# A change to a kernel

A Trainium2 kernel in Tile for eight cores. Each change is traced through the code before it is run; then its result is given, and at the end why.

## The inputs

From the reference program:

~~~python
D_MODEL = 1024
BATCH = 1
SEQ = 1024
DEPTH = 1
N_MIXERS = 2
CHUNK = 64
NORM_EPS = 1e-6
ML_HEADS = 4
ML_QK_DIM = D_MODEL // (2 * ML_HEADS)
ML_V_DIM = D_MODEL // ML_HEADS
ML_QK_WIDTH = ML_HEADS * ML_QK_DIM
ML_V_WIDTH = ML_HEADS * ML_V_DIM
ML_PROJ = 2 * ML_QK_WIDTH + 2 * ML_V_WIDTH + 2 * ML_HEADS
ML_GATE_CAP = 15.0
GDN_K_HEADS = 8
GDN_V_HEADS = 16
GDN_HEAD_DIM = 128
GDN_KEY_WIDTH = GDN_K_HEADS * GDN_HEAD_DIM
GDN_VAL_WIDTH = GDN_V_HEADS * GDN_HEAD_DIM
GDN_CONV_DIM = 2 * GDN_KEY_WIDTH + GDN_VAL_WIDTH
GDN_CONV_WIDTH = 4
GDN_PROJ = GDN_CONV_DIM + GDN_VAL_WIDTH + 2 * GDN_V_HEADS
D_FF = ((8 * D_MODEL + 3 * 256 - 1) // (3 * 256)) * 256
N_ML_LAYERS = (DEPTH + N_MIXERS - 1) // N_MIXERS
N_GDN_LAYERS = DEPTH // N_MIXERS
kernel_name = 'hybrid_mlstm_gdn_adaln_block'
_drawn_inputs = setup_float32
def setup_float32(seed: int = 0) -> dict:
    key = jax.random.key(0)
    ks = jax.random.split(key, 20)
    f32 = jnp.float32
    def nrm(k, shape, scale):
        return jax.random.normal(k, shape, f32) * scale
    x = nrm(ks[0], (BATCH, SEQ, D_MODEL), 1.0)
    c = nrm(ks[1], (BATCH, D_MODEL), 1.0)
    ada_w = nrm(ks[2], (DEPTH, D_MODEL, 6 * D_MODEL), 0.5 * D_MODEL ** -0.5)
    ada_b = nrm(ks[3], (DEPTH, 6 * D_MODEL), 0.02)
    ml_w_in = nrm(ks[4], (N_ML_LAYERS, D_MODEL, ML_PROJ), D_MODEL ** -0.5)
    i_bias = nrm(ks[5], (N_ML_LAYERS, ML_HEADS), 0.1)
    f_bias = jnp.linspace(3.0, 6.0, ML_HEADS, dtype=f32)[None, :] + nrm(ks[6], (N_ML_LAYERS, ML_HEADS), 0.1)
    ml_b_if = jnp.concatenate([i_bias, f_bias], axis=-1)
    ml_norm_w = 1.0 + nrm(ks[7], (N_ML_LAYERS, ML_V_WIDTH), 0.02)
    ml_w_out = nrm(ks[8], (N_ML_LAYERS, ML_V_WIDTH, D_MODEL), ML_V_WIDTH ** -0.5)
    gdn_w_in = nrm(ks[9], (N_GDN_LAYERS, D_MODEL, GDN_PROJ), D_MODEL ** -0.5)
    gdn_conv_w = nrm(ks[10], (N_GDN_LAYERS, GDN_CONV_WIDTH, GDN_CONV_DIM), GDN_CONV_WIDTH ** -0.5)
    gdn_a_log = jnp.log(jax.random.uniform(ks[11], (N_GDN_LAYERS, GDN_V_HEADS), f32, 1.0, 16.0))
    dt = jnp.exp(jax.random.uniform(ks[12], (N_GDN_LAYERS, GDN_V_HEADS), f32,
                                    math.log(1e-3), math.log(1e-1)))
    gdn_dt_bias = dt + jnp.log(-jnp.expm1(-dt))
    gdn_norm_w = 1.0 + nrm(ks[13], (N_GDN_LAYERS, GDN_HEAD_DIM), 0.02)
    gdn_w_out = nrm(ks[14], (N_GDN_LAYERS, GDN_VAL_WIDTH, D_MODEL), GDN_VAL_WIDTH ** -0.5)
    ffn_w_gate_up = nrm(ks[15], (DEPTH, D_MODEL, 2 * D_FF), D_MODEL ** -0.5)
    ffn_w_down = nrm(ks[16], (DEPTH, D_FF, D_MODEL), D_FF ** -0.5)
    final_norm_w = 1.0 + nrm(ks[17], (D_MODEL,), 0.02)
    return {'x': x, 'c': c, 'ada_w': ada_w, 'ada_b': ada_b,
            'ml_w_in': ml_w_in, 'ml_b_if': ml_b_if, 'ml_norm_w': ml_norm_w, 'ml_w_out': ml_w_out,
            'gdn_w_in': gdn_w_in, 'gdn_conv_w': gdn_conv_w, 'gdn_a_log': gdn_a_log,
            'gdn_dt_bias': gdn_dt_bias, 'gdn_norm_w': gdn_norm_w, 'gdn_w_out': gdn_w_out,
            'ffn_w_gate_up': ffn_w_gate_up, 'ffn_w_down': ffn_w_down, 'final_norm_w': final_norm_w}
def setup_float32(seed=0):
    import zlib
    import numpy as np
    out = dict(_drawn_inputs(seed))
    spreads = {}
    factors = {}
    for name, (base, spread) in spreads.items():
        noise = np.random.default_rng([zlib.crc32(name.encode()), seed]).standard_normal(out[name].shape)
        drawn = base * np.exp(spread * noise) if base else spread * noise
        out[name] = jnp.asarray(drawn.astype(out[name].dtype))
    for name, factor in factors.items():
        out[name] = (out[name] * factor).astype(out[name].dtype)
    return out
def setup_inputs():
    return {k: jnp.asarray(v).astype(jnp.bfloat16) for k, v in setup_float32(0).items()}
~~~

## The kernel

This version passes the check below.

~~~python
import concourse.bass as bass
import concourse.tile as tile
from concourse import mybir
from concourse.libnrt import PhysicalAddress, get_dma_mask_from_physical, logical_to_physical_core_id
from concourse.masks import make_identity, make_upper_triangular
from concourse.kernels.custom_comms.mesh import tile_mesh_allgather_device, tile_mesh_alltoall_device
from concourse.kernels.custom_comms.operand import DstId, remote_transfer
AF = mybir.ActivationFunctionType
OP = mybir.AluOpType
F32 = mybir.dt.float32
BF = mybir.dt.bfloat16
AX = mybir.AxisListType
ALL = ("core_a", "core_b", "hbm")
GROUPS = [list(range(8))]
P = 128
KT = 8
EPS = 1e-6
FF = 2816
FH = FF // 2
NJ = FH // P
OC = ((0, 320), (320, 640), (640, 896), (896, 1024))
EARLY = ("ada", "wqk", "mine", "wv", "wo", "M", "cmg", "mi", "qT", "kT", "Ed", "v_sb", "zeros", "xn", "wg", "kw", "F", "qs")
def input_shard_spec():
    return {
        "ada_w": (None, ALL, None),
        "c": (None, ALL),
        "x": (None, ALL, None),
    }
def route(arm, rank):
    lg = arm.logical % 128
    src = arm.pa.phys
    dst = logical_to_physical_core_id(lg - lg % 8 + rank, arm.node_id_4 & 1, trn_type="TRN2")
    pa = PhysicalAddress.from_phys(dst)
    mask = get_dma_mask_from_physical(src, dst)
    return DstId(rid=pa.rid, pnc=pa.pnc), mask
def after(tc, ins, other, sync=True):
    cls = mybir.DependencyClass.Sync if sync else mybir.DependencyClass.NoSync
    tc.add_manual_dep(ins.ins, other.ins.name, mybir.DependencyInfo(cls, mybir.DependencyReason.DATA),
                      reason="order")
class Ordered:
    def __init__(self, tc, eng):
        self.tc, self.eng, self.ordered, self.last = tc, eng, False, None
    def _run(self, ins):
        if self.ordered and self.last is not None:
            after(self.tc, ins, self.last, sync=False)
        self.last = ins
        return ins
    def __getattr__(self, name):
        fn = getattr(self.eng, name)
        return lambda *a, **k: self._run(fn(*a, **k))
class Scalar(Ordered):
    def __init__(self, tc):
        super().__init__(tc, tc.nc.scalar)
        self.load, self.since = None, []
    def table(self, name):
        load = self.eng.preload_act_table_set(name)
        for one in self.since:
            after(self.tc, load, one, sync=False)
        if self.load is not None:
            after(self.tc, load, self.load, sync=False)
        self.load, self.since = load, []
    def _run(self, ins):
        after(self.tc, ins, self.load, sync=False)
        self.since.append(ins)
        return super()._run(ins)
class Loads:
    def __init__(self, tc):
        self.tc, self.last = tc, None
    def __call__(self, out, in_, hold=None):
        ins = self.tc.nc.sync.dma_start(out, in_)
        if self.last is not None:
            after(self.tc, ins, self.last, sync=False)
        if hold is not None:
            after(self.tc, ins, hold)
        self.last = ins
        return ins
def kernel(tc, ins, outs):
    nc = tc.nc
    out = outs[0]
    x = ins["x"][0]
    act = Scalar(tc)
    ve = Ordered(tc, nc.vector)
    pe = Ordered(tc, nc.tensor)
    load = Loads(tc)
    w_in = ins["ml_w_in"][0].rearrange("(k p) n -> p k n", p=P)
    with tc.tile_pool(name="const", bufs=1) as const, \
         tc.tile_pool(name="work", bufs=2) as work, \
         tc.psum_pool(name="psa", bufs=4) as psa, \
         tc.psum_pool(name="psw", bufs=4) as psw:
        early_cm = tc.tile_pool(name="early", bufs=1)
        early = early_cm.__enter__()
        def T_(shape, dt, name, pool=None):
            return (pool or (early if name in EARLY or name[:2] in ("pt", "hT", "E_") else const)).tile(
                shape, dt, name=name)
        ccol = T_([P, 1], BF, "ccol")
        nc.scalar.dma_start(ccol[:], ins["c"].rearrange("o p -> p o"))
        xown = T_([P, 1024], BF, "xown")
        load(xown[:], x)
        ada = T_([P, 6144], BF, "ada")
        load(ada[:, 0:2048], ins["ada_w"][0][:, 0:2048])
        wo = T_([P, KT, 1024], BF, "wo")
        pid = nc.sync.partition_id()
        hd = pid // 2
        fh = (pid % 2) * FH
        adab = T_([56, P], BF, "adab")
        load(adab[0:48, :], ins["ada_b"][0].rearrange("(c p) -> c p", p=P))
        load(adab[48:56, :], ins["ml_norm_w"][0].rearrange("(c p) -> c p", p=P))
        wg = T_([P, KT, 8], BF, "wg")
        load(wg[:], w_in[:, :, 3072:3080])
        bif = T_([P, 8], BF, "bif")
        load(bif[:], ins["ml_b_if"][:].partition_broadcast(P))
        wqk = T_([P, KT, P], BF, "wqk")
        wv = T_([P, KT, P], BF, "wv")
        load(wqk[:], w_in[:, :, bass.ds(hd * 128 + (pid % 2) * 512, 128)])
        idb = T_([P, P], BF, "idb")
        make_identity(nc, idb[:])
        act.table("natural_log_exp_and_others")
        epsc = T_([P, 1], F32, "epsc")
        ve.memset(epsc[:], EPS)
        def rsqrt(o, i, bias=0.0):
            act.activation(o, i, AF.Ln, bias=bias)
            act.activation(o, o, AF.Exp, scale=-0.5)
        mhalf = T_([P, 4], F32, "mhalf")
        nc.gpsimd.memset(mhalf[:], -0.5)
        def pool_rsqrt(o):
            nc.gpsimd.tensor_tensor(o, o, mhalf[:, 0:o.free_size()], OP.pow)
        cc_ = T_([P, 1], F32, "cc_")
        ve.tensor_scalar(cc_[:], ccol[:], -1.0, 80.0, OP.mult, OP.min)
        ce = T_([P, 1], F32, "ce")
        act.activation(ce[:], cc_[:], AF.Exp)
        ve.tensor_scalar(ce[:], ce[:], 1.0, None, OP.add)
        ve.reciprocal(ce[:], ce[:])
        cact = T_([P, 1], BF, "cact")
        ve.tensor_tensor(cact[:], ccol[:], ce[:], OP.mult)
        ve.ordered = pe.ordered = True
        bps = psa.tile([P, 56], BF, name="bps", tag="a")
        pe.transpose(bps[:], adab[:], idb[:56, :56])
        b8 = T_([P, 48], F32, "b8")
        ve.tensor_scalar(b8[:], bps[:, 0:48], 0.125, None, OP.mult)
        for lo in (8, 32):
            ve.tensor_scalar(b8[:, lo:lo + 8], b8[:, lo:lo + 8], 0.125, None, OP.add)
        nwh = T_([P, 8], F32, "nwh")
        ve.tensor_scalar(nwh[:], bps[:, 48:56], 0.5, None, OP.mult)
        sq = work.tile([P, 1024], BF, name="sq")
        r1 = T_([P, 1], F32, "r1")
        act.activation(sq[:], xown[:], AF.Square, scale=1.0 / 32.0, accum_out=r1[:])
        rsqrt(r1[:], r1[:], epsc[:])
        xn = T_([P, 1024], BF, "xn")
        ve.tensor_scalar(xn[:], xown[:], r1[:], None, OP.mult)
        def mod_part(lo, hi):
            n = hi - lo
            mps = psa.tile([P, n], F32, name=f"mps{lo}", tag="a")
            for q in range(n):
                pe.matmul(mps[:, q:q + 1], ada[:, (lo + q) * P:(lo + q + 1) * P], cact[:],
                                 start=True, stop=True)
            mp = T_([P, n], F32, f"mp{lo}")
            return mp, ve.tensor_tensor(mp[:], mps[:], b8[:, lo:hi], OP.add)
        def mod_sum(mall, lo, hi):
            ms = T_([P, hi - lo], F32, f"ms{lo}")
            ve.tensor_reduce(ms[:], mall[:].rearrange("p r f -> p f r"), AX.X, OP.add)
            return ms
        mp1, mp1_done = mod_part(0, 16)
        mall1 = T_([P, 8, 16], F32, "mall1")
        tile_mesh_allgather_device(tc, mall1[:], mp1[:], "R p f -> S p R f", replica_groups=GROUPS)
        load(wv[:], w_in[:, :, bass.ds(pid * 128 + 1024, 128)], mp1_done)
        def warm(n, src):
            junk = psa.tile([P, 256], F32, name="junk", tag="a")
            for _ in range(n):
                pe.matmul(junk[:, 0:src.free_size()], idb[:], src, start=True, stop=True)
        warm(3, xown[:, 0:256])
        tps = [psa.tile([P, 4, P], BF, name=f"tp{c}", tag="a") for c in range(2)]
        for q in range(KT):
            k = (0, 2, 1, 3)[q // 2] * 2 + q % 2
            pe.transpose(tps[k // 2 % 2][:, k // 4 * 2 + k % 2, :], xn[:, k * P:(k + 1) * P], idb[:])
        warm(8, xn[:, 0:256])
        ms1 = mod_sum(mall1, 0, 16)
        sh1 = ms1[:, 0:8]
        sc1 = ms1[:, 8:16]
        hc = [T_([P, 2, P], BF, f"hc{c}") for c in range(4)]
        hT = [T_([P, 8, 2, P], BF, f"hT{c}") for c in range(4)]
        for c in range(4):
            for k2 in range(2):
                k = 2 * c + k2
                if c % 2 == 0:
                    ve.tensor_scalar(hc[c][:, k2, :], tps[0][:, c + k2, :], sc1[:, k:k + 1], sh1[:, k:k + 1],
                                            OP.mult, OP.add)
                else:
                    act.activation(hc[c][:, k2, :], tps[1][:, c - 1 + k2, :], AF.Identity, bias=sh1[:, k:k + 1],
                                   scale=sc1[:, k:k + 1])
        triu = T_([P, P], F32, "triu")
        make_upper_triangular(nc, triu[:])
        onesf = T_([P, P], F32, "onesf")
        ve.memset(onesf[:], 1.0)
        mg = T_([P, 8, 3], F32, "mg")
        ga = T_([P, 8, 3], F32, "ga")
        with tc.collective(replica_groups=GROUPS, shared_outs=[t[:] for t in hT] + [ga[:]], sems=5,
                           stream="pieces") as cc:
            def piece(c):
                inc = cc.remote_dma_broadcast_einops(hT[c][:].rearrange("p r k t -> p r (k t)"),
                                                     hc[c][:].rearrange("p k t -> p (k t)"),
                                                     remote_sem=cc.sems[c], repeat="R p f -> S p R f")
                cc.wait_inc(cc.sems[c], inc, acquire=[hT[c][:]])
            for c in range(3):
                piece(c)
            mp_ = [psw.tile([P, 512], F32, name="mp_", tag="w") for _ in range(2)]
            def project(ks):
                for k in ks:
                    for hf in range(2):
                        pe.matmul(mp_[hf][:], wqk[:, k, :], hT[k // 2][:, 4 * hf:4 * hf + 4, k % 2, :],
                                  start=(k == 0), stop=(k == KT - 1))
            gp = psa.tile([P, 8], F32, name="gp", tag="a")
            for k in range(KT):
                pe.matmul(gp[:], hc[k // 2][:, k % 2, :], wg[:, k, :], start=(k == 0), stop=(k == KT - 1))
            warm(10, xn[:, 0:256])
            z = T_([P, 8], F32, "z")
            ve.tensor_tensor(z[:], gp[:], bif[:], OP.add)
            ve.tensor_scalar(z[:], z[:], 2.0 / 15.0, 80.0, OP.mult, OP.min)
            act.activation(z[:], z[:], AF.Exp)
            ve.tensor_scalar(z[:], z[:], 1.0, None, OP.add)
            ve.reciprocal(z[:], z[:])
            ve.tensor_scalar(z[:], z[:], -30.0, 15.0, OP.mult, OP.add)
            L = T_([P, 4], F32, "L")
            act.activation(L[:], z[:, 4:8], AF.Exp, scale=-1.0)
            act.activation(L[:], L[:], AF.Ln, bias=1.0)
            lp = psa.tile([P, 2, 4], F32, name="lp", tag="a")
            pe.matmul(lp[:, 0, :], triu[:], L[:], start=True, stop=True)
            pe.matmul(lp[:, 1, :], onesf[:], L[:], start=True, stop=True)
            mgv = mg[:].rearrange("p (h i) c -> p h i c", i=2)
            ve.tensor_tensor(mgv[:, :, :, 0], z[:, 0:4].unsqueeze(2).to_broadcast([P, 4, 2]),
                             lp[:, 0, :].unsqueeze(2).to_broadcast([P, 4, 2]), OP.add)
            for q in range(2):
                mg_done = ve.tensor_copy(mgv[:, :, :, q + 1], lp[:, q, :].unsqueeze(2).to_broadcast([P, 4, 2]))
            load(wo[:, 0:2, :], w_in[:, 0:2, 2048:3072], mg_done)
            load(ada[:, 2048:4096], ins["ada_w"][0][:, 2048:4096])
            ig = cc.remote_dma_broadcast_einops(ga[:], mg[:], remote_sem=cc.sems[4], rearrange="R p S t -> S p R t")
            cc.wait_inc(cc.sems[4], ig, acquire=[ga[:]])
            piece(3)
            sent = nc.cur_bb.bb.instructions
            last_piece = [i for i in sent if "RemoteDMABroadcast" in type(i).__name__][-1]
        act.ordered = True
        zeros = T_([P, 512], F32, "zeros")
        nc.gpsimd.memset(zeros[:], 0.0)
        off = T_([P, 9], F32, "off")
        ve.memset(off[:, 0:1], 0.0)
        ve.tensor_tensor_scan(off[:, 1:9], zeros[:, 0:8], ga[:, :, 2], 0.0, OP.add, OP.add)
        gcol = T_([P, 8], F32, "gcol")
        gcol_done = ve.tensor_tensor(gcol[:], ga[:, :, 0], off[:, 0:8], OP.add)
        em = T_([P, 8], F32, "em")
        ve.tensor_tensor(em[:], ga[:, :, 1], off[:, 0:8], OP.add)
        cmask = T_([P, P], F32, "cmask")
        nc.gpsimd.memset(cmask[:], 0.0)
        nc.gpsimd.affine_select(out=cmask[:], in_=cmask[:], compare_op=OP.is_ge, fill=1e30,
                                base=0, pattern=[[1, P]], channel_multiplier=-1)
        idf = T_([P, P], F32, "idf")
        make_identity(nc, idf[:])
        cmg = T_([P, 8, P], F32, "cmg")
        for hf in range(2):
            nc.gpsimd.tensor_tensor(cmg[:, 4 * hf:4 * hf + 4, :], cmask[:].unsqueeze(1).to_broadcast([P, 4, P]),
                                    gcol[:, 4 * hf:4 * hf + 4].unsqueeze(2).to_broadcast([P, 4, P]), OP.subtract)
        M = T_([P, 1024], F32, "M")
        mi = T_([P, 8, P], F32, "mi")
        wsc = T_([P, 4], F32, "wsc")
        m511 = M[:, 511:512]
        def gate_rows(hf):
            gr = psa.tile([P, 512], F32, name="gr", tag="a")
            for b in range(4):
                pe.matmul(gr[:, b * P:(b + 1) * P], gcol[:, 4 * hf + b:4 * hf + b + 1].to_broadcast([P, P]), idf[:],
                          start=True, stop=True)
            ve.tensor_tensor_scan(M[:, hf * 512:(hf + 1) * 512], zeros[:], gr[:], m511 if hf else 0.0, OP.max, OP.max)
        def masked(hf):
            hs = slice(4 * hf, 4 * hf + 4)
            Mh = M[:, hf * 512:(hf + 1) * 512].rearrange("p (a b) -> p a b", a=4)
            ve.tensor_tensor(cmg[:, hs, :], cmg[:, hs, :], Mh, OP.add)
        project(range(0, 6))
        gate_rows(0)
        project(range(6, KT))
        mine = T_([P, 1024], BF, "mine")
        qT = T_([P, 1024], BF, "qT")
        kT = T_([P, 1024], BF, "kT")
        act.activation(mine[:, 0:512], mp_[0][:], AF.Copy, scale=128.0 ** -0.25)
        mine_done = ve.tensor_scalar(mine[:, 512:1024], mp_[1][:], 128.0 ** -0.25, None, OP.mult)
        masked(0)
        ve.tensor_scalar(wsc[:], gcol[:, 0:4], m511, None, OP.subtract)
        gate_rows(1)
        masked(1)
        def behind(cc):
            tc.add_manual_dep(cc.barrier_signals[0], last_piece.name,
                              mybir.DependencyInfo(mybir.DependencyClass.NoSync, mybir.DependencyReason.DATA),
                              reason="order")
        with tc.collective(replica_groups=GROUPS, shared_outs=[qT[:], kT[:]], sems=4,
                           alternate_barrier_sems=True) as cc:
            behind(cc)
            for arm in tc.SwitchCoreId([mybir.EngineType.Pool], n=128):
                rank = arm.logical % 8
                own, mask0 = route(arm, rank)
                mate, mask1 = route(arm, rank ^ 1)
                assert mask0 == mask1 == 0xFFFF
                for hf in range(2):
                    sl = slice(hf * 512, (hf + 1) * 512)
                    dst = (qT, kT)[rank % 2][:, sl]
                    cc.remote_dma_fused([remote_transfer(
                        dst_ids=[own, mate], dma_engine_mask=0xFFFF, remote_sem=cc.sems[2 * (rank % 2) + hf].sem,
                        src=mine[:, sl], dsts=[dst, dst])])
            for hf in range(2):
                for q, t in enumerate((qT, kT)):
                    cc.wait_inc(cc.sems[2 * q + hf], 16, acquire=[t[:, hf * 512:(hf + 1) * 512]])
        for hf in range(2):
            hs = slice(4 * hf, 4 * hf + 4)
            Mh = M[:, hf * 512:(hf + 1) * 512].rearrange("p (a b) -> p a b", a=4)
            nc.gpsimd.tensor_tensor(mi[:, hs, :], Mh, idf[:].unsqueeze(1).to_broadcast([P, 4, P]), OP.mult)
        wout = T_([P, KT, 1024], BF, "wout")
        fnw = T_([P, 1024], BF, "fnw")
        wgu = T_([P, KT, 2, FH], BF, "wgu")
        wosrc = ins["ml_w_out"][0].rearrange("(k p) n -> p k n", p=P)
        gsrc = ins["ffn_w_gate_up"][0].rearrange("(k p) (g n) -> p k g n", p=P, g=2)
        dsrc = ins["ffn_w_down"][0]
        load(ada[:, 4096:6144], ins["ada_w"][0][:, 4096:6144], mine_done)
        for q in range(1, 4):
            load(wo[:, 2 * q:2 * q + 2, :], w_in[:, 2 * q:2 * q + 2, 2048:3072])
        bulk = []
        for lo, hi in OC:
            bulk.append((wout[:, :, lo:hi], wosrc[:, :, lo:hi]))
        for j0, w in ((0, 3 * P), (3 * P, 4 * P), (7 * P, 4 * P)):
            for k in range(KT):
                bulk.append((wgu[:, k, :, j0:j0 + w], gsrc[:, k, :, bass.ds(fh + j0, w)]))
        bulk.insert(20, (fnw[:], ins["final_norm_w"][:].partition_broadcast(P)))
        def load_bulk(n, hold=None):
            for q in range(n):
                load(*bulk.pop(0), hold if q == 0 else None)
        v_sb = T_([P, 8, 129], BF, "v_sb")
        nc.gpsimd.memset(v_sb[:, :, 128:129], 1.0)
        def vproj(b4):
            ps = psa.tile([P, 4, P], F32, name="vps", tag="a")
            for i in range(4):
                for k in range(KT):
                    pe.matmul(ps[:, i, :], hT[k // 2][:, 4 * b4 + i, k % 2, :], wv[:, k, :],
                              start=(k == 0), stop=(k == KT - 1))
            act.copy(v_sb[:, 4 * b4:4 * b4 + 4, 0:128], ps[:])
        Es = {}
        def decay(hf, i):
            j, w = 4 * hf + i, (3 - i) * P
            Es[j] = T_([P, w], BF, f"E_{j}")
            act.activation(Es[j][:], M[:, (j + 1) * P:(j + 1) * P + w], AF.Exp, bias=gcol[:, j:j + 1], scale=-1.0)
        def diagonal(hf):
            act.activation(Ed[:, 4 * hf:4 * hf + 4, :], cmg[:, 4 * hf:4 * hf + 4, :], AF.Exp, scale=-1.0)
        Ed = T_([P, 8, P], BF, "Ed")
        F = T_([P, 512], BF, "F")
        qs = T_([P, 512], BF, "qs")
        for i in range(3):
            decay(0, i)
        diagonal(0)
        y = T_([P, 8, 130], BF, "y")
        yss = y[:].rearrange("p a b -> p (a b)").bitcast(F32).rearrange("p (a b) -> p a b", a=8)
        pts = {}
        def scores(hf):
            for i in range(4):
                j, w = 4 * hf + i, (4 - i) * P
                sps = psw.tile([P, 512], F32, name="sps", tag="w")
                pe.matmul(sps[:, 0:w], kT[:, j * P:(j + 1) * P], qT[:, j * P:j * P + w], start=True, stop=True)
                pt = pts[j] = T_([P, w], BF, f"pt{j}")
                ve.tensor_tensor(pt[:, 0:P], sps[:, 0:P], Ed[:, j, :], OP.mult)
                if i < 3:
                    ve.tensor_tensor(pt[:, P:w], sps[:, P:w], Es[j][:], OP.mult)
        dda = T_([P, 8], F32, "dda")
        def values(tts):
            n = len(tts)
            nd = psa.tile([P, n, 256], F32, name="nd", tag="a")
            hs = slice(tts[0], tts[0] + n)
            for ti, tt in enumerate(tts):
                j0 = tt // 4 * 4
                if j0:
                    pe.matmul(nd[:, ti, 0:129], qs[:, (tt - 4) * P:(tt - 3) * P], cst[:], start=True, stop=False)
                for j in range(j0, tt + 1):
                    pe.matmul(nd[:, ti, 0:129], pts[j][:, (tt - j) * P:(tt - j + 1) * P], v_sb[:, j, :],
                              start=(j == 0), stop=(j == tt))
            for ti, tt in enumerate(tts):
                sqh = work.tile([P, P], BF, name="sqh")
                act.activation(sqh[:], nd[:, ti, 0:128], AF.Square, scale=1.0 / 16.0, accum_out=yss[:, tt, 64:65])
            ve.tensor_copy(y[:, hs, 0:128], nd[:, :, 0:128])
            ve.tensor_copy(dda[:, hs], nd[:, :, 128])
        def tail():
            dd = T_([P, 8], F32, "dd")
            ve.scalar_tensor_tensor(dd[:], dda[:], -1.0, em[:], OP.mult, OP.max)
            ve.tensor_tensor(dd[:], dd[:], dda[:], OP.max)
            ve.scalar_tensor_tensor(dd[:], dd[:], 0.5 * EPS, dd[:], OP.mult, OP.mult)
            return ve.tensor_tensor(yss[:, :, 64], yss[:, :, 64], dd[:], OP.add)
        so1 = T_([P, 1024], BF, "so1")
        def ogate(nh):
            ps = psw.tile([P, 512], F32, name="ops", tag="w")
            for k in range(KT):
                pe.matmul(ps[:], hc[k // 2][:, k % 2, :], wo[:, k, nh * 512:(nh + 1) * 512],
                          start=(k == 0), stop=(k == KT - 1))
            act.activation(so1[:, nh * 512:(nh + 1) * 512], ps[:], AF.Tanh, scale=0.5)
        def gate_add(nh):
            ve.tensor_scalar(so1[:, nh * 512:(nh + 1) * 512], so1[:, nh * 512:(nh + 1) * 512], 1.0, None, OP.add)
        vproj(0)
        scores(0)
        act.activation(wsc[:], wsc[:], AF.Exp)
        for i in range(3):
            decay(1, i)
        diagonal(1)
        act.activation(F[:], M[:, 512:1024], AF.Exp, bias=m511, scale=-1.0)
        ktp = psa.tile([P, 4, P], BF, name="ktp", tag="a")
        for j in range(4):
            pe.transpose(ktp[:, j, :], kT[:, j * P:(j + 1) * P], idb[:])
        kw = T_([P, 4, P], BF, "kw")
        ve.tensor_tensor(kw[:], ktp[:], wsc[:].unsqueeze(2).to_broadcast([P, 4, P]), OP.mult)
        vproj(1)
        for w in (64, 32, 16, 8, 4, 2, 1):
            nc.gpsimd.tensor_tensor(mi[:, :, 0:w], mi[:, :, 0:w], mi[:, :, w:2 * w], OP.add)
        nc.gpsimd.tensor_tensor(em[:], em[:], mi[:, :, 0], OP.subtract)
        scores(1)
        ve.tensor_tensor(qs[:], qT[:, 512:1024], F[:], OP.mult)
        cps = psw.tile([P, 129], F32, name="cps", tag="w")
        for j in range(4):
            pe.matmul(cps[:], kw[:, j, :], v_sb[:, j, :], start=(j == 0), stop=(j == 3))
        cst = T_([P, 129], BF, "cst")
        act.copy(cst[:], cps[:])
        values((0, 1))
        values((2, 3))
        mp2, _ = mod_part(16, 48)
        act.activation(em[:], em[:], AF.Exp)
        values((4, 5))
        values((6, 7))
        act.table("silu_and_others")
        tail()
        load_bulk(1)
        yr = T_([P, 8, 130], BF, "yr")
        yrf = yr[:].rearrange("p a b -> p (a b)").bitcast(F32)
        mall2 = T_([P, 8, 32], F32, "mall2")
        with tc.collective(replica_groups=GROUPS, shared_outs=[yr[:], mall2[:]], sems=2,
                           stream="heads") as cc:
            behind(cc)
            yv = yrf.rearrange("p (a b) -> p a b", a=8)
            i0 = cc.remote_dma_broadcast_einops(yv, yss, remote_sem=cc.sems[0], rearrange="R p S t -> S p R t")
            i1 = cc.remote_dma_broadcast_einops(mall2[:], mp2[:], remote_sem=cc.sems[1], repeat="R p f -> S p R f")
            cc.wait_inc(cc.sems[0], i0, acquire=[yr[:]])
            cc.wait_inc(cc.sems[1], i1, acquire=[mall2[:]])
        ogate(0)
        ogate(1)
        grow = [T_([P, 1024], BF, "g1row"), T_([P, 1024], BF, "g2row")]
        def gate_row(t, col, nm):
            gb = T_([P, 8], BF, nm + "b")
            ve.tensor_copy(gb[:], col)
            for hf in range(2):
                ps = psa.tile([P, 512], F32, name="gps", tag="a")
                for k in range(4):
                    pe.matmul(ps[:, k * P:(k + 1) * P], gb[:, 4 * hf + k:4 * hf + k + 1].to_broadcast([P, P]),
                              idb[:], start=True, stop=True)
                act.copy(t[:, hf * 512:(hf + 1) * 512], ps[:])
        warm(14, qT[:, 0:256])
        early_cm.__exit__(None, None, None)
        late_cm = tc.tile_pool(name="late", bufs=1)
        late = late_cm.__enter__()
        wd = T_([P, NJ, 1024], BF, "wd", late)
        for j in range(NJ):
            bulk.append((wd[:, j, :], dsrc[bass.ds(fh + j * P, P), :]))
        rs = T_([P, 4], F32, "rs")
        ssv = yrf.rearrange("p (h i b) -> p h i b", h=4, i=2)
        rs_add = ve.tensor_tensor(rs[:], ssv[:, :, 0, 64], ssv[:, :, 1, 64], OP.add)
        load_bulk(15, rs_add)
        pool_rsqrt(rs[:])
        yn = T_([P, 8, P], BF, "yn")
        def gated(h):
            hs = slice(4 * h, 4 * h + 4)
            gate_add(h)
            ve.tensor_tensor(yn[:, hs, :], yr[:, hs, 0:128],
                             so1[:, h * 512:(h + 1) * 512].rearrange("p (i n) -> p i n", i=4), OP.mult)
        gated(0)
        ms2 = mod_sum(mall2, 16, 48)
        gate_row(grow[0], ms2[:, 0:8], "g1")
        drs = T_([P, 4, P], BF, "drs")
        ve.tensor_tensor(drs[:], idb[:].unsqueeze(1).to_broadcast([P, 4, P]),
                         rs[:].unsqueeze(2).to_broadcast([P, 4, P]), OP.mult)
        gated(1)
        sh2 = ms2[:, 8:16]
        sc2 = ms2[:, 16:24]
        parts = ((0, 3), (3, 5), (5, 8))
        ytp = [psa.tile([P, hi - lo, P], F32, name="ytp", tag="a") for lo, hi in parts]
        ynT = [T_([P, hi - lo, P], BF, f"ynT{lo}") for lo, hi in parts]
        where = {k: (q, k - lo) for q, (lo, hi) in enumerate(parts) for k in range(lo, hi)}
        for k in range(KT):
            q, i = where[k]
            pe.matmul(ytp[q][:, i, :], yn[:, k, :], drs[:, k // 2, :], start=True, stop=True)
        for q, (lo, hi) in enumerate(parts):
            if q == 1:
                for k in range(lo, hi):
                    act.activation(ynT[q][:, k - lo, :], ytp[q][:, k - lo, :], AF.Copy, scale=nwh[:, k:k + 1])
            else:
                ve.tensor_tensor(ynT[q][:], ytp[q][:], nwh[:, lo:hi].unsqueeze(2).to_broadcast([P, hi - lo, P]),
                                 OP.mult)
        x1 = T_([P, 1024], F32, "x1")
        xb = T_([P, 1024], BF, "xb")
        s2 = T_([P, 5], F32, "s2")
        ve.memset(s2[:, 4:5], EPS)
        for nq, (lo, hi) in enumerate(OC):
            sl = slice(lo, hi)
            ops = psw.tile([P, hi - lo], F32, name="ops", tag="w")
            for k in range(KT):
                q, i = where[k]
                pe.matmul(ops[:], ynT[q][:, i, :], wout[:, k, sl], start=(k == 0), stop=(k == KT - 1))
            ve.tensor_tensor(x1[:, sl], ops[:], grow[0][:, sl], OP.mult)
            ve.tensor_tensor(x1[:, sl], x1[:, sl], xown[:, sl], OP.add)
            sq = work.tile([P, 320], BF, name="sq2")
            act.activation(sq[:, 0:hi - lo], x1[:, sl], AF.Square, scale=1.0 / 32.0, accum_out=s2[:, nq:nq + 1])
            if nq == 3:
                ve.tensor_copy(xb[:, sl], x1[:, sl])
            else:
                nc.gpsimd.tensor_copy(xb[:, sl], x1[:, sl])
        g2b = T_([P, 8], BF, "g2b")
        ve.tensor_copy(g2b[:], ms2[:, 24:32])
        g2ps = [psw.tile([P, 512], F32, name="g2ps", tag="w") for _ in range(2)]
        for k in range(8):
            pe.matmul(g2ps[k // 4][:, k % 4 * P:(k % 4 + 1) * P], g2b[:, k:k + 1].to_broadcast([P, P]),
                      idb[:], start=True, stop=True)
        warm(3, grow[0][:, 0:256])
        ve.ordered = act.ordered = pe.ordered = False
        r2 = T_([P, 1], F32, "r2")
        ve.tensor_reduce(r2[:], s2[:], AX.X, OP.add)
        pool_rsqrt(r2[:])
        dr2 = T_([P, P], BF, "dr2")
        ve.tensor_scalar(dr2[:], idb[:], r2[:], None, OP.mult)
        h2T = [T_([P, 2, 4, P], BF, f"h2T{c}") for c in range(2)]
        tps = [psa.tile([P, 4, P], F32, name=f"tq{c}", tag="a") for c in range(2)]
        for q in range(KT):
            k = q // 2 + q % 2 * 4
            pe.matmul(tps[k // 4][:, k % 4, :], xb[:, k * P:(k + 1) * P], dr2[:], start=True, stop=True)
        for k in range(KT):
            o = h2T[k // 4][:, 0, k % 4, :]
            if k < 4:
                ev = ve.tensor_scalar(o, tps[0][:, k, :], sc2[:, k:k + 1], sh2[:, k:k + 1], OP.mult, OP.add)
            else:
                act.activation(o, tps[1][:, k - 4, :], AF.Identity, bias=sh2[:, k:k + 1], scale=sc2[:, k:k + 1])
        def to_partner(moves):
            with tc.collective(replica_groups=GROUPS, shared_outs=[d for d, _ in moves], sems=len(moves),
                               alternate_barrier_sems=True) as cc:
                for arm in tc.SwitchCoreId([mybir.EngineType.Pool], n=128):
                    to, mask = route(arm, arm.logical % 8 ^ 1)
                    assert mask == 0xFFFF
                    for q, (dst, src) in enumerate(moves):
                        cc.remote_dma_fused([remote_transfer(dst_ids=[to], dma_engine_mask=mask,
                                                             remote_sem=cc.sems[q].sem, src=src, dst=dst)])
                for q, (dst, _) in enumerate(moves):
                    cc.wait_inc(cc.sems[q], 16, acquire=[dst])
        load_bulk(13, ev)
        to_partner([(h2T[c][:, 1, :, :], h2T[c][:, 0, :, :]) for c in range(2)])
        actT = T_([P, NJ, 256], BF, "actT", late)
        pgs = {}
        def gate_up(j, part):
            cs = slice(part.start * P, part.stop * P)
            for g in range(2):
                for k in range(KT):
                    pe.matmul(pgs[j][:, g, cs], wgu[:, k, g, j * P:(j + 1) * P], h2T[k // 4][:, part, k % 4, :],
                                     start=(k == 0), stop=(k == KT - 1))
        def product(j):
            sg_ = work.tile([P, 256], F32, name="sg_")
            act.activation(sg_[:], pgs[j][:, 0, :], AF.Silu)
            return ve.tensor_tensor(actT[:, j, :], sg_[:], pgs[j][:, 1, :], OP.mult)
        for part in (slice(0, 1), slice(1, 2)):
            for j in range(3):
                if part.start == 0:
                    pgs[j] = psa.tile([P, 2, 256], F32, name="pg", tag="a")
                gate_up(j, part)
        for j in range(3):
            prod = product(j)
        load_bulk(NJ, prod)
        og = T_([P, 7, 2, 512], BF, "og", late)
        after(tc, nc.gpsimd.memset(og[:], 0.0), prod)
        for hf in range(2):
            act.copy(grow[1][:, hf * 512:(hf + 1) * 512], g2ps[hf][:])
        for j in range(3, NJ):
            pgs[j] = psa.tile([P, 2, 256], F32, name="pg", tag="a")
            gate_up(j, slice(0, 2))
            product(j)
        act.table("natural_log_exp_and_others")
        part = T_([P, 2, 512], BF, "part", late)
        rpart = T_([P, 2, 512], BF, "rpart", late)
        for j in range(NJ):
            ve.tensor_tensor(wd[:, j, :], wd[:, j, :], grow[1][:], OP.mult)
        def down(dp, tok, sl, stop):
            for j in range(NJ):
                pe.matmul(dp, actT[:, j, tok * P:(tok + 1) * P], wd[:, j, sl], start=(j == 0),
                                 stop=stop and j == NJ - 1)
        halves = [slice(0, 512), slice(512, 1024)]
        pd = [psa.tile([P, 512], F32, name="pd", tag="a") for _ in halves]
        for nh, sl in enumerate(halves):
            down(pd[nh][:], 1, sl, True)
            if nh == 0:
                ve.tensor_copy(part[:, 0, :], pd[nh][:])
            else:
                act.copy(part[:, 1, :], pd[nh][:])
        to_partner([(rpart[:, nh, :], part[:, nh, :]) for nh in range(2)])
        xr = T_([P, 2, 512], BF, "xr", late)
        for nh in range(2):
            ve.tensor_tensor(xr[:, nh, :], x1[:, halves[nh]], rpart[:, nh, :], OP.add)
        s3 = T_([P, 3], F32, "s3")
        zf = T_([P, 1024], F32, "zf", late)
        chunks = ((0, 512), (512, 768), (768, 1024))
        dqs = [psa.tile([P, hi - lo], F32, name="dq", tag="a") for lo, hi in chunks]
        def finish(q):
            lo, hi = chunks[q]
            pe.matmul(dqs[q][:], idb[:], xr[:].rearrange("p h n -> p (h n)")[:, lo:hi], start=False, stop=True)
            sq = work.tile([P, 512], BF, name="sq3")
            act.activation(sq[:, 0:hi - lo], dqs[q][:], AF.Square, scale=1.0 / 32.0, accum_out=s3[:, q:q + 1])
            ve.tensor_tensor(zf[:, lo:hi], dqs[q][:], fnw[:, lo:hi], OP.mult)
        down(dqs[0][:], 0, slice(*chunks[0]), False)
        down(dqs[1][:], 0, slice(*chunks[1]), False)
        finish(0)
        finish(1)
        down(dqs[2][:], 0, slice(*chunks[2]), False)
        finish(2)
        r3 = T_([P, 1], F32, "r3")
        ve.tensor_reduce(r3[:], s3[:], AX.X, OP.add)
        rsqrt(r3[:], r3[:], epsc[:])
        of = T_([P, 2, 512], BF, "of", late)
        ve.tensor_scalar(of[:, 0, :], zf[:, 0:512], r3[:], None, OP.mult)
        act.activation(of[:, 1, :], zf[:, 512:1024], AF.Copy, scale=r3[:])
        with tc.collective(replica_groups=GROUPS, shared_outs=[og[:]], sems=14, alternate_barrier_sems=True) as cc:
            for arm in tc.SwitchCoreId([mybir.EngineType.Pool], n=256):
                rank = arm.logical % 8
                if rank:
                    to, mask = route(arm, 0)
                    assert bin(mask).count("1") == (16 if rank < 4 else 8)
                    for h in range(2):
                        cc.remote_dma_fused([remote_transfer(dst_ids=[to], dma_engine_mask=mask,
                                                             remote_sem=cc.sems[7 * h + rank - 1].sem,
                                                             src=of[:, h, :], dst=og[:, rank - 1, h, :])])
                else:
                    cc.wait_entry_barrier(synchronizes=[og[:]])
                    for q in range(14):
                        r, h = q % 7, q // 7
                        cc.wait_inc(cc.sems[q], 16 if r < 3 else 8, acquire=[og[:, r, h, :]])
        for h in range(2):
            for r in range(8):
                src = og[:, r - 1, h, :] if r else of[:, h, :]
                (nc.sync if r % 2 == 0 else nc.scalar).dma_start(out[0, r * P:(r + 1) * P, h * 512:(h + 1) * 512], src)
        late_cm.__exit__(None, None, None)
~~~

## The check

Each version is built for the chip and then run in the instruction-level simulator with its race detector on. The run must end, and the outputs must be finite and agree with the reference within bounds. A version can fail by a data race, a semaphore race, a deadlock, NaN or inf, wrong values, a read of memory that it has not written, or a refusal by the build. The simulator fills memory that was never written with NaN and refuses most reads of bytes that still belong to an earlier tile. Tile gives a tile its slot at its first write; tiles of one tag take their slots in the order in which the code first writes them, while other ready work may be reordered; a deadlock over slots is found when the kernel is built. The race detector takes semaphore waits and drains, with what follows from them, as order. Queue order serves between TensorE's matmuls and transposes, except in the row-tile case below; on another engine it does not order a compute instruction's write after an earlier compute instruction's read, whatever the distance. It also counts as data races, when nothing orders them, two engines on one PSUM bank and 32-partition quadrant, reads included; two matmuls from different row tiles of one tiling mode into one bank and quadrant; and two Pool instructions in which different Q7 cores both read or both write the same 16 partitions, the cores being counted from each operand's start partition. A wait on an engine's compute instruction covers its earlier compute instructions. Most reads of SBUF or PSUM bytes last written under another tensor's name are refused, padding included.

## Change 1, to the kernel above

~~~diff
--- before.py
+++ after.py
@@ -309,7 +309,7 @@
             Mh = M[:, hf * 512:(hf + 1) * 512].rearrange("p (a b) -> p a b", a=4)
             nc.gpsimd.tensor_tensor(mi[:, hs, :], Mh, idf[:].unsqueeze(1).to_broadcast([P, 4, P]), OP.mult)
         wout = T_([P, KT, 1024], BF, "wout")
-        fnw = T_([P, 1024], BF, "fnw")
+        fnw = T_([P, 512], BF, "fnw")
         wgu = T_([P, KT, 2, FH], BF, "wgu")
         wosrc = ins["ml_w_out"][0].rearrange("(k p) n -> p k n", p=P)
         gsrc = ins["ffn_w_gate_up"][0].rearrange("(k p) (g n) -> p k g n", p=P, g=2)
@@ -323,7 +323,7 @@
         for j0, w in ((0, 3 * P), (3 * P, 4 * P), (7 * P, 4 * P)):
             for k in range(KT):
                 bulk.append((wgu[:, k, :, j0:j0 + w], gsrc[:, k, :, bass.ds(fh + j0, w)]))
-        bulk.insert(20, (fnw[:], ins["final_norm_w"][:].partition_broadcast(P)))
+        bulk.insert(20, (fnw[:], ins["final_norm_w"][bass.ds(pid % 2 * 512, 512)].partition_broadcast(P)))
         def load_bulk(n, hold=None):
             for q in range(n):
                 load(*bulk.pop(0), hold if q == 0 else None)
@@ -438,7 +438,9 @@
             cc.wait_inc(cc.sems[1], i1, acquire=[mall2[:]])
         ogate(0)
         ogate(1)
-        grow = [T_([P, 1024], BF, "g1row"), T_([P, 1024], BF, "g2row")]
+        grow = [T_([P, 1024], BF, "g1row")]
+        grow2 = T_([P, 512], BF, "g2row")
+        odd = nc.vector.partition_id() % 2
         def gate_row(t, col, nm):
             gb = T_([P, 8], BF, nm + "b")
             ve.tensor_copy(gb[:], col)
@@ -452,9 +454,13 @@
         early_cm.__exit__(None, None, None)
         late_cm = tc.tile_pool(name="late", bufs=1)
         late = late_cm.__enter__()
-        wd = T_([P, NJ, 1024], BF, "wd", late)
-        for j in range(NJ):
-            bulk.append((wd[:, j, :], dsrc[bass.ds(fh + j * P, P), :]))
+        wd = T_([P, 2 * NJ, 512], BF, "wd", late)
+        dv = dsrc.rearrange("(w j p) n -> w p j n", w=2, p=P)
+        for w in range(2):
+            sel = pid % 2 if w == 0 else 1 - pid % 2
+            for j0, j1 in ((0, 3), (3, 6), (6, 9), (9, 11)):
+                bulk.append((wd[:, w * NJ + j0:w * NJ + j1, :],
+                             dv[bass.ds(sel, 1), :, j0:j1, bass.ds(pid % 2 * 512, 512)].rearrange("w p j n -> p (w j) n")))
         rs = T_([P, 4], F32, "rs")
         ssv = yrf.rearrange("p (h i b) -> p h i b", h=4, i=2)
         rs_add = ve.tensor_tensor(rs[:], ssv[:, :, 0, 64], ssv[:, :, 1, 64], OP.add)
@@ -507,12 +513,11 @@
                 ve.tensor_copy(xb[:, sl], x1[:, sl])
             else:
                 nc.gpsimd.tensor_copy(xb[:, sl], x1[:, sl])
-        g2b = T_([P, 8], BF, "g2b")
-        ve.tensor_copy(g2b[:], ms2[:, 24:32])
-        g2ps = [psw.tile([P, 512], F32, name="g2ps", tag="w") for _ in range(2)]
-        for k in range(8):
-            pe.matmul(g2ps[k // 4][:, k % 4 * P:(k % 4 + 1) * P], g2b[:, k:k + 1].to_broadcast([P, P]),
-                      idb[:], start=True, stop=True)
+        g2b = T_([P, 4], BF, "g2b")
+        ve.tensor_copy(g2b[:], ms2[:, bass.ds(odd * 4 + 24, 4)])
+        g2ps = psw.tile([P, 512], F32, name="g2ps", tag="w")
+        for k in range(4):
+            pe.matmul(g2ps[:, k * P:(k + 1) * P], g2b[:, k:k + 1].to_broadcast([P, P]), idb[:], start=True, stop=True)
         warm(3, grow[0][:, 0:256])
         ve.ordered = act.ordered = pe.ordered = False
         r2 = T_([P, 1], F32, "r2")
@@ -531,20 +536,31 @@
                 ev = ve.tensor_scalar(o, tps[0][:, k, :], sc2[:, k:k + 1], sh2[:, k:k + 1], OP.mult, OP.add)
             else:
                 act.activation(o, tps[1][:, k - 4, :], AF.Identity, bias=sh2[:, k:k + 1], scale=sc2[:, k:k + 1])
-        def to_partner(moves):
-            with tc.collective(replica_groups=GROUPS, shared_outs=[d for d, _ in moves], sems=len(moves),
-                               alternate_barrier_sems=True) as cc:
-                for arm in tc.SwitchCoreId([mybir.EngineType.Pool], n=128):
-                    to, mask = route(arm, arm.logical % 8 ^ 1)
-                    assert mask == 0xFFFF
-                    for q, (dst, src) in enumerate(moves):
-                        cc.remote_dma_fused([remote_transfer(dst_ids=[to], dma_engine_mask=mask,
-                                                             remote_sem=cc.sems[q].sem, src=src, dst=dst)])
-                for q, (dst, _) in enumerate(moves):
-                    cc.wait_inc(cc.sems[q], 16, acquire=[dst])
+        OWN, PARTNER = 0, 1
+        xs = T_([P, 2, 512], BF, "xs", late)
+        halves = [slice(0, 512), slice(512, 1024)]
+        def send(cc, to, mask, sem, dst, src):
+            cc.remote_dma_fused([remote_transfer(dst_ids=[to], dma_engine_mask=mask, remote_sem=sem.sem,
+                                                 src=src, dst=dst)])
         load_bulk(13, ev)
-        to_partner([(h2T[c][:, 1, :, :], h2T[c][:, 0, :, :]) for c in range(2)])
-        actT = T_([P, NJ, 256], BF, "actT", late)
+        with tc.collective(replica_groups=GROUPS, shared_outs=[t[:, PARTNER, :, :] for t in h2T] + [xs[:]], sems=4,
+                           alternate_barrier_sems=True) as cc:
+            for arm in tc.SwitchCoreId([mybir.EngineType.Pool], n=128):
+                r = arm.logical % 8
+                to, mask = route(arm, r ^ 1)
+                me, _ = route(arm, r)
+                assert mask == 0xFFFF
+                for c in range(2):
+                    send(cc, to, mask, cc.sems[c], h2T[c][:, PARTNER, :, :], h2T[c][:, OWN, :, :])
+                send(cc, to, mask, cc.sems[2], xs[:, r % 2, :], xb[:, halves[1 - r % 2]])
+                send(cc, me, mask, cc.sems[3], xs[:, r % 2, :], xb[:, halves[r % 2]])
+            for c in range(2):
+                cc.wait_inc(cc.sems[c], 16, acquire=[h2T[c][:, PARTNER, :, :]])
+            for c in range(2, 4):
+                cc.wait_inc(cc.sems[c], 16, acquire=[xs[:]])
+        runs = ((0, 4), (4, 8), (8, 10), (10, 11))
+        run_of = {j: (q, j - lo) for q, (lo, hi) in enumerate(runs) for j in range(lo, hi)}
+        actT = [[T_([P, hi - lo, 2, P], BF, f"actT{w}{lo}", late) for lo, hi in runs] for w in range(2)]
         pgs = {}
         def gate_up(j, part):
             cs = slice(part.start * P, part.stop * P)
@@ -555,7 +571,13 @@
         def product(j):
             sg_ = work.tile([P, 256], F32, name="sg_")
             act.activation(sg_[:], pgs[j][:, 0, :], AF.Silu)
-            return ve.tensor_tensor(actT[:, j, :], sg_[:], pgs[j][:, 1, :], OP.mult)
+            q, i = run_of[j]
+            for w in range(2):
+                ws = slice(w * P, (w + 1) * P)
+                slot = odd if w == OWN else 1 - odd
+                done = ve.tensor_tensor(actT[0][q][:, i, bass.ds(slot, 1), :], sg_[:, ws].unsqueeze(1),
+                                        pgs[j][:, 1, ws].unsqueeze(1), OP.mult)
+            return done
         for part in (slice(0, 1), slice(1, 2)):
             for j in range(3):
                 if part.start == 0:
@@ -563,75 +585,84 @@
                 gate_up(j, part)
         for j in range(3):
             prod = product(j)
-        load_bulk(NJ, prod)
-        og = T_([P, 7, 2, 512], BF, "og", late)
-        after(tc, nc.gpsimd.memset(og[:], 0.0), prod)
-        for hf in range(2):
-            act.copy(grow[1][:, hf * 512:(hf + 1) * 512], g2ps[hf][:])
+        load_bulk(len(bulk), prod)
+        SL = 518
+        og = [T_([P, 8, SL], BF, f"og{t}", late) for t in range(2)]
+        ogf = [t[:].rearrange("p a b -> p (a b)").bitcast(F32).rearrange("p (a b) -> p a b", a=8) for t in og]
+        for t in range(2):
+            after(tc, nc.gpsimd.memset(og[t][:], 0.0), prod)
+            nc.gpsimd.memset(ogf[t][:, :, 258:259], 0.5 * EPS)
+        act.copy(grow2[:], g2ps[:])
         for j in range(3, NJ):
             pgs[j] = psa.tile([P, 2, 256], F32, name="pg", tag="a")
             gate_up(j, slice(0, 2))
             product(j)
         act.table("natural_log_exp_and_others")
-        part = T_([P, 2, 512], BF, "part", late)
-        rpart = T_([P, 2, 512], BF, "rpart", late)
-        for j in range(NJ):
-            ve.tensor_tensor(wd[:, j, :], wd[:, j, :], grow[1][:], OP.mult)
-        def down(dp, tok, sl, stop):
+        for j in range(2 * NJ):
+            ve.tensor_tensor(wd[:, j, :], wd[:, j, :], grow2[:], OP.mult)
+        with tc.collective(replica_groups=GROUPS, shared_outs=[t[:] for t in actT[1]], sems=len(runs),
+                           alternate_barrier_sems=True) as cc:
+            for arm in tc.SwitchCoreId([mybir.EngineType.Pool], n=128):
+                to, mask = route(arm, arm.logical % 8 ^ 1)
+                for q in range(len(runs)):
+                    send(cc, to, mask, cc.sems[q], actT[1][q][:], actT[0][q][:])
+            for q in range(len(runs)):
+                cc.wait_inc(cc.sems[q], 16, acquire=[actT[1][q][:]])
+        cut = ((0, 320), (320, 512))
+        pd = [[psw.tile([P, 512], F32, name="pd", tag="w")]]
+        pd.append([psw.tile([P, hi - lo], F32, name="pd", tag="w") for lo, hi in cut])
+        spans = [((0, 512),), cut]
+        def down(t, c, w):
+            lo, hi = spans[t][c]
+            o = pd[t][c][:]
+            if w == 0:
+                pe.matmul(o, idb[:], xs[:, t, lo:hi], start=True, stop=False)
             for j in range(NJ):
-                pe.matmul(dp, actT[:, j, tok * P:(tok + 1) * P], wd[:, j, sl], start=(j == 0),
-                                 stop=stop and j == NJ - 1)
-        halves = [slice(0, 512), slice(512, 1024)]
-        pd = [psa.tile([P, 512], F32, name="pd", tag="a") for _ in halves]
-        for nh, sl in enumerate(halves):
-            down(pd[nh][:], 1, sl, True)
-            if nh == 0:
-                ve.tensor_copy(part[:, 0, :], pd[nh][:])
-            else:
-                act.copy(part[:, 1, :], pd[nh][:])
-        to_partner([(rpart[:, nh, :], part[:, nh, :]) for nh in range(2)])
-        xr = T_([P, 2, 512], BF, "xr", late)
-        for nh in range(2):
-            ve.tensor_tensor(xr[:, nh, :], x1[:, halves[nh]], rpart[:, nh, :], OP.add)
-        s3 = T_([P, 3], F32, "s3")
-        zf = T_([P, 1024], F32, "zf", late)
-        chunks = ((0, 512), (512, 768), (768, 1024))
-        dqs = [psa.tile([P, hi - lo], F32, name="dq", tag="a") for lo, hi in chunks]
-        def finish(q):
-            lo, hi = chunks[q]
-            pe.matmul(dqs[q][:], idb[:], xr[:].rearrange("p h n -> p (h n)")[:, lo:hi], start=False, stop=True)
+                q, i = run_of[j]
+                pe.matmul(o, actT[w][q][:, i, t, :], wd[:, w * NJ + j, lo:hi], start=False,
+                          stop=w == 1 and j == NJ - 1)
+        def rows(t, c):
+            lo, hi = spans[t][c]
             sq = work.tile([P, 512], BF, name="sq3")
-            act.activation(sq[:, 0:hi - lo], dqs[q][:], AF.Square, scale=1.0 / 32.0, accum_out=s3[:, q:q + 1])
-            ve.tensor_tensor(zf[:, lo:hi], dqs[q][:], fnw[:, lo:hi], OP.mult)
-        down(dqs[0][:], 0, slice(*chunks[0]), False)
-        down(dqs[1][:], 0, slice(*chunks[1]), False)
-        finish(0)
-        finish(1)
-        down(dqs[2][:], 0, slice(*chunks[2]), False)
-        finish(2)
-        r3 = T_([P, 1], F32, "r3")
-        ve.tensor_reduce(r3[:], s3[:], AX.X, OP.add)
-        rsqrt(r3[:], r3[:], epsc[:])
-        of = T_([P, 2, 512], BF, "of", late)
-        ve.tensor_scalar(of[:, 0, :], zf[:, 0:512], r3[:], None, OP.mult)
-        act.activation(of[:, 1, :], zf[:, 512:1024], AF.Copy, scale=r3[:])
-        with tc.collective(replica_groups=GROUPS, shared_outs=[og[:]], sems=14, alternate_barrier_sems=True) as cc:
-            for arm in tc.SwitchCoreId([mybir.EngineType.Pool], n=256):
-                rank = arm.logical % 8
-                if rank:
-                    to, mask = route(arm, 0)
-                    assert bin(mask).count("1") == (16 if rank < 4 else 8)
-                    for h in range(2):
-                        cc.remote_dma_fused([remote_transfer(dst_ids=[to], dma_engine_mask=mask,
-                                                             remote_sem=cc.sems[7 * h + rank - 1].sem,
-                                                             src=of[:, h, :], dst=og[:, rank - 1, h, :])])
-                else:
-                    cc.wait_entry_barrier(synchronizes=[og[:]])
-                    for q in range(14):
-                        r, h = q % 7, q // 7
-                        cc.wait_inc(cc.sems[q], 16 if r < 3 else 8, acquire=[og[:, r, h, :]])
-        for h in range(2):
-            for r in range(8):
-                src = og[:, r - 1, h, :] if r else of[:, h, :]
-                (nc.sync if r % 2 == 0 else nc.scalar).dma_start(out[0, r * P:(r + 1) * P, h * 512:(h + 1) * 512], src)
+            act.activation(sq[:, 0:hi - lo], pd[t][c][:], AF.Square, scale=1.0 / 32.0,
+                           accum_out=ogf[t][:, 0, 256 + c:257 + c])
+            ve.tensor_tensor(og[t][:, 0, lo:hi], pd[t][c][:], fnw[:, lo:hi], OP.mult)
+        def gather(t):
+            with tc.collective(replica_groups=GROUPS, shared_outs=[og[t][:, 1:8, :]], sems=7, stream=f"rows{t}",
+                               alternate_barrier_sems=True) as cc:
+                for arm in tc.SwitchCoreId([mybir.EngineType.Pool], n=256):
+                    rank = arm.logical % 8
+                    if rank:
+                        to, mask = route(arm, 0)
+                        assert bin(mask).count("1") == (16 if rank < 4 else 8)
+                        send(cc, to, mask, cc.sems[rank - 1], ogf[t][:, rank, :], ogf[t][:, 0, :])
+                    else:
+                        cc.wait_entry_barrier(synchronizes=[og[t][:, 1:8, :]])
+                        for r in range(1, 8):
+                            cc.wait_inc(cc.sems[r - 1], 16 if r < 4 else 8, acquire=[og[t][:, r, :]])
+        def store(t):
+            r3 = T_([P, 4], F32, f"r3{t}")
+            for g2 in range(2):
+                gs = slice(2 * g2, 2 * g2 + 2)
+                ve.tensor_reduce(r3[:, gs], ogf[t][:, 4 * g2:4 * g2 + 4, 256:259].rearrange("p (g r) c -> p g r c", r=2),
+                                 AX.XY, OP.add)
+                pool_rsqrt(r3[:, gs])
+                for g in range(2 * g2, 2 * g2 + 2):
+                    v = og[t][:, 2 * g:2 * g + 2, 0:512]
+                    ve.tensor_scalar(v, v, r3[:, g:g + 1], None, OP.mult)
+                    (nc.sync if g % 2 == 0 else nc.scalar).dma_start(
+                        out[0, (2 * g + t) * P:(2 * g + t + 1) * P, :].rearrange("p (r n) -> p r n", r=2), v)
+        down(0, 0, 0)
+        down(1, 0, 0)
+        down(0, 0, 1)
+        rows(0, 0)
+        gather(0)
+        down(1, 0, 1)
+        rows(1, 0)
+        store(0)
+        down(1, 1, 0)
+        down(1, 1, 1)
+        rows(1, 1)
+        gather(1)
+        store(1)
         late_cm.__exit__(None, None, None)
~~~

### Trace

1. Hunks in order.
 - `fnw` becomes [P,512], loaded from the core's own column half.
 - `g2row` becomes [P,512], and `odd` is a Vector-engine register value.
 - `wd` becomes [P,22,512], filled by 8 loads with dynamic row and column choices.
 - `g2b` is [P,4] from a dynamic slice of `ms2`, and `g2ps` is one tag-"w" bank.
 - The first partner exchange now also moves `xs`, with 4 semaphores.
 - `actT` becomes two sets of four run tiles, and `product` writes dynamic slots.
 - `og` becomes two [P,8,518] tiles with f32 statistics in each slot's tail.
 - An exchange of `actT` replaces the exchange of partial sums. `pd` moves to tag "w".
 - Two gathers of 7 semaphores each are followed by an in-place scale and 8 stores.

2. Load count. `bulk` starts as 4 `wout` + 24 `wgu` + 1 `fnw` = 29. The calls `load_bulk(1)`, `load_bulk(15, rs_add)` and `load_bulk(13, ev)` take exactly 29. The 8 `wd` entries remain for `load_bulk(len(bulk), prod)`, so the constant NJ is no longer needed and no pop finds an empty list.

3. Do the `wd` rows match the activations? `dsrc.rearrange("(w j p) n -> w p j n", w=2, p=P)` splits 2816 rows into 2 x 11 x 128. For w=0, `sel = pid % 2`, which is the half that `fh` gives to `wgu`; for w=1 it is the partner's half. The chunks (0,3),(3,6),(6,9),(9,11) cover j=0..10. Columns start at `pid % 2 * 512`. An even core therefore holds columns 0-511 of all 2816 rows. The final rearrange merges a size-1 `w` with `j`, leaving partition, j and n. The registers come from `nc.sync`, the engine that issues these loads. The builder's code for the merge is not printed.

4. Gate rows. `ms2` has 32 columns, and 24:32 is the second gate. `bass.ds(odd * 4 + 24, 4)` is 24..27 or 28..31, inside the tile. Four matmuls fill columns 0-511 of one bank. `act.copy(grow2[:], g2ps[:])` empties it, and all 22 `wd` rows are multiplied by those same 512 columns. The slice and the column half agree.

5. The `xs` exchange. On core 0, slot 0 gets its own `xb[:, 0:512]` through semaphore 3; core 1 sends `xb[:, halves[0]]` into slot 1 through semaphore 2. On core 1, slot 1 is its own columns 512-1023, and slot 0 comes from core 0 as `halves[1]`. Both halves are written. Waits of 16 on semaphores 2 and 3 both carry `acquire=[xs[:]]`, before `pe.matmul(o, idb[:], xs[:, t, lo:hi], start=True...)`. Each semaphore has one sender per core, so no other increment can meet its wait.

6. `product` with dynamic slots. Own tokens (w=0) go to slot `odd`, partner tokens to `1 - odd`: core 0 writes slots 0 then 1, core 1 writes 1 then 0. Slot index is therefore the token owner on both cores. j=0 lands in run 0 item 0, j=5 in run 1 item 1, j=10 in run 3 item 0. The shapes are [P,1,128] for output and both inputs, with one input in SBUF and one in PSUM, which the VectorE limit of one PSUM tensor input allows. Every byte of `actT[0][q]` is written before `send(... actT[1][q][:], actT[0][q][:])`.

7. Does `down` read arrived data? w=0 reads local `actT[0]`; w=1 reads `actT[1]`, whose four waits of 16 acquire each tile. `wd[:, w * NJ + j]` pairs with the same half by step 3. The two cores each produce their 512 columns for tokens t=0 and t=1.

8. PSUM. Tag "w" has 4 slots. After four `ops` tiles come `g2ps`, `pd[0][0]`, `pd[1][0]` and `pd[1][1]`, in first-write order. Each takes the slot of an `ops` tile already read for `x1`. The three accumulation groups stay open together in separate banks, and each starts with its own `start=True` matmul over its whole width. The Trainium skill's page on PSUM says that such a flag clears bits only in its own bank, so interleaving `down(0,0,0)`, `down(1,0,0)`, `down(0,0,1)` loses no partial sum. Readers on ScalarE and VectorE share a bank, and Tile serializes same-bank pairs of engines.

9. Space. Late: `actT` +5632, `og` 16576 against 14336 is +2240, `xs` +2048; `part`, `rpart`, `xr`, `zf` and `of` removed give −12288. That is −2368 bytes. The const pool loses 2048. It shrinks, so the passing total covers it.

10. Statistics. 518 bf16 is 259 f32, so data occupy f32 0-255, accumulators 256 and 257, the constant 258. For t=0 only column 256 is written by `rows`; 257 stays zero from the memset. For t=1 the spans 320 and 192 fill 256 and 257. Summing two slots adds 2 x 0.5 x EPS = EPS. Scale 1/32 squared is 1/1024 over both halves. The two memsets overlap in bytes on Pool, on one tile, so Tile adds the wait between them; both start at partition 0, so each Q7 core meets only its own partitions.

11. Gather. Rank r sends 259 f32 of slot 0 into slot r of core 0. Waits are 16 for r=1..3 and 8 for r=4..7, equal to the asserted mask counts. The memset of core 0's slots precedes its entry signal through `shared_outs`. Rank 0 waits on Pool inside the arm, yet other ranks need nothing from it there except entry signals, so no cycle appears.

12. Is the in-place scale in `store` a race on ranks 1-7? `ve.tensor_scalar(v, v, r3...)` with g=0 writes slot 0, which the remote transfer reads. The old `of` source was never rewritten, so this is a new access. The send names `src=ogf[t][:, 0, :]`, a view of the same tile, and Tile records read-then-write dependencies and emits their waits. How the library reports the end of a remote transfer's local read lies in lines left out. No printed line breaks it.

13. Other ranks' stores read slots 1-7 zeroed by the memset, with sum EPS, so the power −0.5 is finite. On core 0, slots 2g and 2g+1 are the two column halves of token block 2g+t, matching `out[0, (2 * g + t) * P...]`. `fnw` is the sender's own half, applied before sending.

14. Streams "rows0" and "rows1" are each used once. The default stream now holds three alternating collectives instead of four. Barrier internals are left out.

15. Weighing: indices, halves, counts, banks and initial writes all agree. The riskiest new access is the scale of `og[t][:, 0]` after its send, closed by Tile's tracked dependency from `src=ogf[t][:, 0, :]`, as far as the printed lines show. The dynamic slices are second. The forecast is that it passes, with a data race at that scale as the chief alternative.

Verdict before the run: it passes the check (chance of passing: 66 in 100).

### Result

The version passed the check.

## Why change 1 passed

A near version produced NaN or inf:

~~~text
concourse.bass_interp.WorkerFailure: Worker process crashed during simulation: 2 (exit code 1), 3 (exit code 1), 4 (exit code 1), 6 (exit code 1), 7 (exit code 1)
Worker 2 raised bass_rust.NonfiniteError: r30_3000 has 128 nonfinite elements, 100%
(The other workers' errors are in this exception's `raised`, and on stderr.)
~~~

From that version to this one:

~~~diff
--- before.py
+++ after.py
@@ -592,5 +592,5 @@
         for t in range(2):
             after(tc, nc.gpsimd.memset(og[t][:], 0.0), prod)
-            nc.gpsimd.memset(ogf[t][:, 0, 258:259], 0.5 * EPS)
+            nc.gpsimd.memset(ogf[t][:, :, 258:259], 0.5 * EPS)
         act.copy(grow2[:], g2ps[:])
         for j in range(3, NJ):
@@ -636,5 +636,5 @@
                         to, mask = route(arm, 0)
                         assert bin(mask).count("1") == (16 if rank < 4 else 8)
-                        send(cc, to, mask, cc.sems[rank - 1], og[t][:, rank, :], og[t][:, 0, :])
+                        send(cc, to, mask, cc.sems[rank - 1], ogf[t][:, rank, :], ogf[t][:, 0, :])
                     else:
                         cc.wait_entry_barrier(synchronizes=[og[t][:, 1:8, :]])
~~~

The risk sits in `store`, which all eight cores run although only rank 0 receives rows. On ranks 1 to 7 no transfer fills local slots 1 to 7; the memset to 0.0 leaves zeros there. `pool_rsqrt` then raises each pair's sum to -0.5.

The line that keeps this finite is `nc.gpsimd.memset(ogf[t][:, :, 258:259], 0.5 * EPS)`. It puts the constant in all eight slots, so every pair sums to at least EPS.

The near version wrote it only in slot 0. There column 0 of `r3` (slots 0 and 1) stayed positive, but column 1 (slots 2 and 3) was 0 on non-receiving ranks, and 0 to the power -0.5 is inf. That fits `r30_3000`, the t=0 tile, and listed workers whose ranks are all nonzero. The 128 elements at 100% likely are the [P,1] scalar `r3[:, 1:2]` read by `ve.tensor_scalar`; the message does not name the instruction. Rank 0 gets each sender's constant with the whole slot.

The deciding rule, a zero raised to -0.5, follows from the code and the message. Sending through `ogf` instead of `og` moves the same 518 x 2 = 1036 bytes per partition and writes only rank 0's slots, so it cannot change `r30` on worker 2.

On a chip. No chip run of this version is shown, and a pass in the simulator leaves that open.

The trace in hindsight. Steps 10 and 13 decide it: two constants of 0.5 * EPS sum to EPS, and the idle slots of other ranks are covered.

Step 8, "three accumulation groups stay open together", is wrong for the written order: the t=0 group closes before `down(1, 0, 1)`, and `down(1, 1, 0)` opens after that, so two overlap at most. The separate banks keep the conclusion.

Step 11, "Rank 0 waits on Pool inside the arm", is wrong for `cc.wait_inc`: it only declares a count and holds no engine, and the later reads of `og` wait.

Steps 3, 12 and 14 rested partly on left-out lines. The pass settles, for the simulator, the doubt over scaling slot 0 in place after its send.

To carry over. When only one core receives a gather but every core runs the normalisation after it, check what the idle slots hold on the other cores and that no reciprocal root there is taken of an exact zero.
